# A change to a kernel

A Trainium2 kernel in raw Bass. Each change is traced through the code before it is run; then its result is given, and at the end why.

## The inputs

From the reference program:

~~~python
D_MODEL = 1024
BATCH = 1
SEQ = 256
DEPTH = 2
HEAD_DIM = 64
ROPE_THETA = 10000.0
RET_HEADS = 4
RET_DK = 64
RET_DV = 64
RET_CHUNK = 128
SWA_Q_HEADS = 6
SWA_KV_HEADS = 2
SWA_WINDOW = 128
SWA_BLOCK = 128
MLA_HEADS = 6
MLA_Q_RANK = 384
MLA_KV_RANK = 256
MLA_NOPE = 64
MLA_ROPE = 32
MLA_V = 64
MLA_BLOCK = 128
RET_W = RET_HEADS * RET_DV
SWA_W = SWA_Q_HEADS * HEAD_DIM
MLA_W = MLA_HEADS * MLA_V
D_MIX = RET_W + SWA_W + MLA_W
IN_SIZES = (
    RET_HEADS * RET_DK,
    RET_HEADS * RET_DK,
    RET_W,
    RET_W,
    SWA_Q_HEADS * HEAD_DIM,
    SWA_KV_HEADS * HEAD_DIM,
    SWA_KV_HEADS * HEAD_DIM,
    MLA_Q_RANK,
    MLA_KV_RANK,
    MLA_ROPE,
)
IN_COLS = sum(IN_SIZES)
N_EXPERTS = 16
N_GROUPS = 4
EXPERTS_PER_GROUP = N_EXPERTS // N_GROUPS
TOP_K = 2
D_EXPERT = 256
DEEPNORM_ALPHA = (2 * DEPTH) ** 0.25
DEEPNORM_BETA = (8 * DEPTH) ** -0.25
LN_EPS = 1e-5
RMS_EPS = 1e-6
NEG_INF = -1e30
N_HEADS = 8
N_KV_HEADS = 2
GQA_GROUP = N_HEADS // N_KV_HEADS
def setup_inputs(seed=0):
    out = dict(first_inputs(seed))
    for name, value in second_inputs(seed + 1).items():
        if name != "x":
            out[name + "_2"] = value
    return out
def setup_inputs(seed=0):
    import zlib
    import numpy as np
    out = dict(_drawn_inputs(seed))
    spreads = {}
    factors = {'ret_gn_w': 8.0,
     'swa_sinks': 8.0,
     'mla_q_norm_w': 5.607,
     'mla_kv_norm_w': 5.541,
     'b_gate_2': 8.0,
     'attn_sink_2': 23.925}
    for name, (base, spread) in spreads.items():
        noise = np.random.default_rng([zlib.crc32(name.encode()), seed]).standard_normal(out[name].shape)
        drawn = base * np.exp(spread * noise) if base else spread * noise
        out[name] = __import__('jax').numpy.asarray(drawn.astype(out[name].dtype))
    for name, factor in factors.items():
        out[name] = (out[name] * factor).astype(out[name].dtype)
    return out
~~~

## The kernel

This version passes the check below. Parts that the changes do not touch are left out, as marked.

~~~python
import numpy as np
import concourse.bass as bass
from concourse import mybir
from contextlib import ExitStack
F32 = mybir.dt.float32
F32R = mybir.dt.float32r
I32 = mybir.dt.int32
ACT = mybir.ActivationFunctionType
ALU = mybir.AluOpType
AX = mybir.AxisListType
P = 128
T = 256
NC = T // P
D = 1024
DK = D // P
# ... lines 16 to 27 left out
NE, FE = 16, 256
# ... lines 29 to 34 left out
RING = 3
# ... lines 36 to 63 left out
def _constants():
    f = np.float32
    parts = []
    def put(name, a):
        a = np.ascontiguousarray(a, dtype=f).reshape(P, -1)
        CONST[name] = (sum(p.shape[1] for p in parts), a.shape[1])
        parts.append(a)
    def rotary(theta, d):
        inv = (f(theta) ** (-np.arange(0, d, 2, dtype=f) / f(d))).astype(f)
        ang = np.arange(T, dtype=f)[:, None] * inv[None]
        by_chunk = lambda t: t.reshape(NC, P, d // 2).transpose(1, 0, 2)
        return by_chunk(np.cos(ang)), by_chunk(np.sin(ang))
# ... lines 76 to 92 left out
    common = sum(p.shape[1] for p in parts)
# ... lines 94 to 99 left out
    for w in POOLS:
        lo, hi = np.clip(t - w // 2, 0, T), np.clip(t + w // 2, 0, T)
        s = np.arange(T)[:, None]
        mats.append(np.where((s >= lo) & (s < hi), 1.0 / (hi - lo), 0.0) - (s == t))
    second = np.stack(mats, 1).reshape(NC, P, len(POOLS), T).transpose(1, 0, 2, 3).reshape(P, -1)
    first = np.pad(first, ((0, 0), (0, second.shape[1] - first.shape[1])))
    return np.concatenate([np.concatenate(parts, 1), first, second], 1).astype(f), common, second.shape[1]
# ... lines 107 to 117 left out
def job_table(jobs):
    at, count, release = {}, {}, []
    for n, (name, signal) in enumerate(jobs):
        at.setdefault(name, n)
        count[signal] = count.get(signal, 0) + 1
        release.append((signal, count[signal]))
# ... lines 124 to 131 left out
    def __init__(self, sem, per_layer, first=0):
        self.sem, self.per_layer, self.first = sem, per_layer, first
    def after(self, l, n):
        return l * self.per_layer + (n + self.first)
def program(nc, a, out):
    ctx = ExitStack()
    with ctx:
        def sb(name, shape, dt=F32):
            return ctx.enter_context(nc.sbuf_tensor("sb_" + name, shape, dt))
        def signal(name, per_layer=0, first=0):
            return Signal(ctx.enter_context(nc.semaphore(name)), per_layer, first)
        with ExitStack() as dense:
            ring = lambda name, dt: [dense.enter_context(nc.sbuf_tensor(f"sb_{name}{i}", [P, SLAB], dt)) for i in range(RING)]
            raw, whi, wlo = ring("raw", F32), ring("whi", F32R), ring("wlo", F32R)
        slabs = [sb(f"moe{i}", [P, SLAB]) for i in range(3 * RING)]
        x = sb("x", [P, NC, D])
        op_hi = sb("op_hi", [P, DK, T], F32R)
        op_lo = sb("op_lo", [P, DK, T], F32R)
        lat_hi = sb("lat_hi", [P, 5, T], F32R)
# ... lines 151 to 157 stand in the diff
        rows_of = sb("rows_of", [COLS + 2 * DK * DEPTH, P])
        cols = sb("cols", [P, COLS])
        cur1 = sb("cur1", [P, 7])
        cur2 = sb("cur2", [P, 28])
        sinks = sb("sinks", [P, DEPTH, SWH])
        sinks2 = sb("sinks2", [P, DEPTH, AH])
        nsink = sb("nsink", [P, 2 * AH])
        rbias = sb("rbias", [P, 16])
        poolw = sb("poolw", [P, 4, P])
        half = sb("half", [P, 16])
        rw = sb("rw", [P, DK * NE + 16])
        small = sb("small", [P, 512])
        overflow = sb("overflow", [P, 1], I32)
        pick = sb("pick", [P, 3 * P], F32R)
# ... lines 172 to 176 left out
        unit_work = sb("unit_work", [P, 2 * NC * FE])
        xT = sb("xT", [P, DK, T])
        with ExitStack() as taken:
            xs_hi, xs_lo = (taken.enter_context(nc.sbuf_tensor("sb_" + name, [P, NC, DK, P], F32R)) for name in ("xs_hi", "xs_lo"))
        xT2, sums_of = sb("xT2", [P, DK, T]), sb("sums_of", [P, NC, D])
        in_slot = sb("in_slot", [P, NC, NE, CAP], F32R)
# ... lines 183 to 186 left out
        xg = sb("xg", [P, 2, DK, 8 * CAP])
# ... lines 188 to 230 left out
        normed = proj[:, :, GB:GB + D]
# ... lines 232 to 271 left out
        TPB = 4
        HB, AB = 4, 6
        def by_quarter(ch, h, k):
            return bank[(6, 7, 0, 1)[2 * h + k // 2]][:, (k % 2) * P:(k % 2) * P + P]
        def ybank(ch, n):
            return bank[2 * ch + n]
        def gather_bank(k):
            return bank[(5, 6, 7, 4, 5, 6, 7, 5)[k]]
        def late_bank(k):
# ... lines 281 to 287 stand in the diff
        rw_summed, rw_total, rw_centred = signal("rw_summed"), signal("rw_total"), signal("rw_centred")
        first_hi, first_lo = signal("first_hi"), signal("first_lo")
        part_hi, part_lo = signal("part_hi"), signal("part_lo")
        first_ss, first_rstd = signal("first_ss"), signal("first_rstd")
        moe_in = [signal(f"moe_in{i}", 16 * moe_uses(i)) for i in range(MOE_RING + MOE_FIRST)]
        F = {}
        for name, n, first in (
            ("x_ready", 4, 2), ("cols", 1, 0), ("cur", 1, 0), ("opT", 8, 0), ("op_hi", 4, 0), ("op_lo", 4, 0),
            ("blk_c0", 5, 0), ("proj", 10, 0), ("ss_raw", 4, 0), ("ssq", 1, 0), ("rstd", 1, 0), ("latT", 3, 0),
# ... lines 297 to 308 left out
        ):
            F[name] = signal("f_" + name, n, first)
# ... lines 311 to 320 left out
        ):
            G[name] = signal("g_" + name, n, first)
        final_ss, final_rstd = signal("final_ss"), signal("final_rstd")
        final_scaled, final_a, final_d = signal("final_scaled"), signal("final_a"), signal("final_d")
# ... lines 325 to 328 left out
        def split_hi(act, raw_count, number, slot, first=HALF, second=HALF, parts=(0, 1)):
            for i, (r, h) in enumerate(halves((raw[slot], whi[slot]), first, second)):
                if i not in parts:
                    continue
                if i == 0:
                    act.wait_ge(slab_done.sem, number + 1)
                act.wait_ge(raw_in[slot][i].sem, raw_count)
                nc.scalar.activation(h, r, ACT.Copy).then_inc(hi_made.sem, 1)
        def split_lo(dve, number, slot, first=HALF, second=HALF, parts=(0, 1), on=nc.vector):
            for i, (r, h, o) in enumerate(halves((raw[slot], whi[slot], wlo[slot]), first, second)):
                if i not in parts:
                    continue
                dve.wait_ge(hi_made.sem, number * 2 + (i + 1))
                on.tensor_tensor(o, r, h.bitcast(F32), ALU.subtract).then_inc(lo_made.sem, 1)
        def products(ps, hi, lo, wh, wl, first, last):
            nc.tensor.matmul(ps, hi, wh, start=first, stop=False)
            nc.tensor.matmul(ps, hi, wl, start=False, stop=False)
            return nc.tensor.matmul(ps, lo, wh, start=False, stop=last)
        def moe_done(engine, l, s, layers_ago=0):
            done = F["done_b" if s % 2 else "done_a"]
            engine.wait_ge(done.sem, done.after(l, s // 2 + 1 - layers_ago * (MOE // 2)))
# ... lines 350 to 360 left out
        def _(sp):
# ... lines 362 to 365 left out
            def load(number, slot, pieces, at_once=False):
                if at_once:
                    sp.wait_ge(lo_made.sem, number * 2 + 2)
                for i in (1, 0) if at_once else (0, 1):
                    if not at_once:
                        sp.wait_ge(lo_made.sem, number * 2 + (i + 1))
# ... lines 372 to 387 left out
            for l in range(DEPTH):
# ... lines 389 to 407 left out
                for i, name in enumerate(("ln1_g", "ln1_b")):
                    sp.wait_ge(F["x_ready"].sem, F["x_ready"].after(l, 0))
                    sp.dma_start(table[:, i, :], a[name][bass.ds(l, 1), :].to_broadcast([P, D])).then_inc(F["table"].sem, 16)
# ... lines 411 to 429 left out
                for i in range(RING):
                    number = slab_number(0, S1, l, S1 - RING + i)
                    expert_slab(MOE_FIRST + RAW_SLOT[i], lambda: sp.wait_ge(lo_made.sem, number * 2 + (2 + 2 * RING)))
                for s in range(MOE_FIRST):
                    number = slab_number(0, S1, l, S1_OUT)
                    expert_slab(s, lambda: sp.wait_ge(slab_done.sem, number + (1 + RING)))
                for i in range(RING):
                    number = slab_number(0, S1, l, S1 - RING + i)
                    expert_slab(MOE_FIRST + WHI_SLOT[i], lambda: sp.wait_ge(slab_done.sem, number + (1 + RING)))
                    expert_slab(MOE_FIRST + WLO_SLOT[i], lambda: None)
                expert_slab(MOE_FIRST + XT_SLOT, lambda: sp.wait_ge(F["logit"].sem, F["logit"].after(l, 8)))
                for i, name in enumerate(("ln2_g", "ln2_b")):
                    sp.wait_ge(F["ln1"].sem, F["ln1"].after(l, 4))
                    sp.dma_start(table[:, i, :], a[name][bass.ds(l, 1), :].to_broadcast([P, D])).then_inc(F["table"].sem, 16)
# ... lines 444 to 448 left out
            def ffn(l, j0, w1, w3, w2):
                def up(number, j, u):
                    for h in range(2):
# ... lines 452 to 454 left out
                        load(number + h, slot, up_pieces(l, w1, w3, h, u, slot))
                def down(number, j, u):
                    slot = j % RING
                    v = raw[slot][:, :].rearrange("p (k n) -> p k n", n=D)
                    s = w2[bass.ds(l, 1), bass.ds(u * FE, FE), :].rearrange("l (k p) n -> p (l k) n", p=P)
                    load(number, slot, [(v[:, i:i + 1, :], s[:, i:i + 1, :]) for i in range(2)])
                up(slab_number(BASE2, S2, l, j0), j0, 0)
                with sp.Fori(1, NU2) as u:
                    if j0 == 0:
                        moe_done(sp, DEPTH, last_use(RAW_SLOT[2]), 1)
                    j = u * 3 + (j0 - 1)
                    up(slab_number(BASE2, S2, l, j), j0 + 2, u)
                    down(slab_number(BASE2, S2, l, j + 2), j0 + 4, u - 1)
                j = j0 + 3 * NU2 - 1
                down(slab_number(BASE2, S2, l, j), j, NU2 - 1)
            for l in range(DEPTH):
# ... lines 471 to 477 left out
                sp.dma_start(table[:, :, :].rearrange("p b d -> p (b d)"), a["b_gate_2"][bass.ds(l, 1), :].to_broadcast([P, 2 * D])).then_inc(G["bgate"].sem, 16)
# ... lines 479 to 489 left out
                if l == DEPTH - 1:
                    sp.wait_ge(G["gate_in"].sem, G["gate_in"].after(l, 8))
                    sp.dma_start(table[:, 0, :], a["final_norm_2"].rearrange("(o n) -> o n", o=1).to_broadcast([P, D])).then_inc(block2_in.sem, 16)
                ffn(l, S2_FFN2, a["ffn2_w1_2"], a["ffn2_w3_2"], a["ffn2_w2_2"])
            for ch in range(NC):
                for nh, done in enumerate((final_a, final_d) if ch == 0 else (final_d, final_a)):
                    sp.wait_ge(done.sem, ch + 1)
                    cols_of = slice(512 * nh, 512 * nh + 512)
                    sp.dma_start(out[0, ch * P:ch * P + P, cols_of], normed[:, ch, cols_of]).then_inc(stored.sem, 16)
            sp.wait_ge(stored.sem, 64)
# ... lines 500 to 506 stand in the diff
            pool.sem_inc(F["done_b"].sem, MOE // 2)
            nc.gpsimd.memset(rw[:, DK * NE:], 0.0)
            small_loads = (
                (const[:, P:COMMON], a["constants"][:, P:COMMON]),
                (sinks[:].rearrange("p l h -> p (l h)"), a["swa_sinks"].rearrange("(o l) h -> o (l h)", o=1).to_broadcast([P, DEPTH * SWH])),
                (sinks2[:].rearrange("p l h -> p (l h)"), a["attn_sink_2"].rearrange("(o l) h -> o (l h)", o=1).to_broadcast([P, DEPTH * AH])),
                (rbias[:], a["router_bias"].rearrange("(o n) -> o n", o=1).to_broadcast([P, 16])),
                (rw[:, 0:DK * NE].rearrange("p (k n) -> p k n", k=DK), a["router_w"].rearrange("(k p) n -> p k n", p=P)),
            )
# ... lines 516 to 519 left out
            for name, n in VECTORS1 + VECTORS2 + NORM1:
                pool.dma_start(rows_of[r:r + DEPTH * n, :], a[name].rearrange("l (k p) -> (l k) p", p=P)).then_inc(cols_in.sem, 16)
                r += DEPTH * n
            for dst, src in small_loads:
                pool.dma_start(dst, src).then_inc(small_in.sem, 16)
            pool.wait_ge(small_in.sem, 16 * len(small_loads))
            pool.sem_inc(set_up.sem, 1)
            pool.wait_ge(lo_made.sem, 2 * S1_UQ + 2 * RING)
            pool.dma_start(per_block[:], a["constants"][:, COMMON:COMMON + PER_BLOCK]).then_inc(block_in.sem, 16)
            def rotate(x1, x2, cos, sin, t1, t2):
# ... lines 530 to 532 left out
                pool.drain()
                tt(x1, x1, cos, ALU.mult)
                tt(x2, x2, cos, ALU.mult)
                pool.drain()
                tt(x1, x1, t2, ALU.subtract)
                tt(x2, x2, t1, ALU.add)
                pool.drain()
            def heads(view, h, d, tab, n):
                return view.rearrange("p (h d) -> p h d", d=d)
            for l in range(DEPTH):
# ... lines 543 to 549 left out
                pool.drain()
# ... lines 551 to 563 left out
                pool.drain()
# ... lines 565 to 575 left out
                for n in range(4):
                    if n == 1:
                        for h in range(2):
                            pool.wait_ge(F["xs_hi"].sem, F["xs_hi"].after(l, h + 1))
                            lo, hi = (t[:, 0, 4 * h:4 * h + 4, :] for t in (xs_lo, xs_hi))
                            v = x[:, 0, 512 * h:512 * h + 512].rearrange("p (q j) -> p j q", j=4)
                            nc.gpsimd.tensor_tensor(lo, v, hi.bitcast(F32), ALU.subtract).then_inc(F["xs_lo0"].sem, 1)
                    if n == 2:
                        moe_done(pool, l, last_use(WLO_SLOT[1]))
                        pool.wait_ge(lo_made.sem, 2 * RING + 2 * slab_number(0, S1, l + 1, 1) + 1)
                        split_lo(pool, slab_number(0, S1, l + 1, 1), 1, parts=(1,), on=nc.gpsimd)
# ... lines 587 to 601 left out
            for l in range(DEPTH):
# ... lines 603 to 611 left out
                    rotate(qk[:, :, 0:8], qk[:, :, 8:16], *tabs, *tmp)
                    src = proj[:, ch, AK:AK + 128].rearrange("p (g d) -> p g d", g=AG)
                    for e in range(2):
                        nc.gpsimd.tensor_copy(ak2[:, ch, :, e, :], src)
                pool.drain()
                pool.sem_inc(G["rot"].sem, 1)
                rms(l, 2)
            for ch in range(NC):
                pool.wait_ge(final_ss.sem, ch + 1)
# ... lines 621 to 627 stand in the diff
            def slab_ready(number):
                pe.wait_ge(lo_made.sem, number * 2 + 2 * (1 + RING))
            def tile(slot, n, half, k, c0, width):
                o = (k * n if k < half else HALF + (k - half) * n) + c0
                return whi[slot][:, o:o + width], wlo[slot][:, o:o + width]
            def tile_pair(slot, k):
                return (t[slot][:, :].rearrange("p (i k n) -> p i k n", i=2, n=FE)[:, :, k, :] for t in (whi, wlo))
            def slab(number, slot, n, tiles, dst, opening, closing, c0_signal=None, hi=op_hi, lo=op_lo, before=None, paired=False, first_half=False):
                if not first_half:
                    slab_ready(number)
                for ch in range(NC):
                    for k, t in enumerate(tiles):
# ... lines 640 to 643 left out
                        if first_half and ch == 0 and k == 1:
                            pe.wait_ge(lo_made.sem, number * 2 + (1 + 2 * RING))
                        if first_half and ch == 0 and k == len(tiles) // 2:
                            slab_ready(number)
                        tok = slice(ch * P, ch * P + P)
                        w = tile_pair(slot, k) if paired else tile(slot, n, (len(tiles) + 1) // 2, k, 0, n)
                        i = products(dst(ch), hi[:, t, tok], lo[:, t, tok], *w,
                                     opening and k == 0, closing and k == len(tiles) - 1)
# ... lines 652 to 664 left out
            def slabs_by_chunk(number, slot, dst, c0_signal, before, paired, hi_ready=None):
                for ch in range(NC):
                    for s in range(2):
                        at = (slot + s) % RING
                        if ch == 0:
                            slab_ready(number + s)
# ... lines 671 to 687 left out
                            i.then_inc(slab_done.sem, 1)
                    if ch == 0:
                        i.then_inc(c0_signal.sem, 1)
            def unit_up(number, slot, h_signal, before, paired):
                slab(number, slot, 512, range(0, 4), lambda ch: bank[HB + ch][:, :], True, False, before=before, paired=paired)
                slab(number + 1, (slot + 1) % RING, 512, range(4, 8), lambda ch: bank[HB + ch][:, :], False, True, h_signal, before=before, paired=paired)
            def unit_transposes(S, l, before, n):
                pe.wait_ge(S["a"].sem, S["a"].after(l, 2 * n))
                for f in range(2):
# ... lines 697 to 703 stand in the diff
                    final = m == len(parts) - 1
                    if final and between is not None:
                        between()
# ... lines 707 to 721 stand in the diff
            by_chunk, by_half = ((0, 0), (0, 1), (1, 0), (1, 1)), ((0, 0), (1, 0), (0, 1), (1, 1))
            def units(S, l, base, per_layer, j0, count, n0, before, parts, between=None, paired=True):
                num = lambda j: slab_number(base, per_layer, l, j)
                if l == 0 and j0 == 0:
# ... lines 726 to 738 stand in the diff
                unit_transposes(S, l, 0, n0 + count)
                unit_down(S, l, num(j + 2), (j0 + 4) % RING, n0 + count - 1, by_chunk[2:4])
                unit_down(S, l, num(j + 3), (j0 + 5) % RING, n0 + count, parts, True, last_hi, last_lo, S["y_part"], between=between)
            class Jobs:
                def __init__(self, S, l, release):
                    self.S, self.l, self.release, self.n = S, l, release, 0
                def take(self):
                    n, self.n = self.n, self.n + 1
                    if n >= 4:
                        name, count = self.release[n - 4]
                        wait(self.S, name, self.l, count)
                    return bank[4 + n % 4]
                def done(self, i):
                    i.then_inc(self.S["job"].sem, 1)
            def transposed_tiles(jobs, tiles):
                for o in range(0, len(tiles), 2):
# ... lines 755 to 759 left out
                    jobs.done(i)
            far = []
            for l in range(DEPTH):
                jobs = Jobs(F, l, RELEASE1)
                num = lambda j: slab_number(0, S1, l, j)
# ... lines 765 to 779 left out
                def block1(b, j, before=None, halves=range(2), first_half=False):
                    n = BLOCKS1[b][1]
                    at = 2 * (b % 2)
                    for h in halves:
                        slab(num(j + h), (j + h) % RING, n, range(4 * h, 4 * h + 4), lambda ch: bank[at + ch][:, 0:n],
# ... lines 785 to 791 left out
                else:
                    slabs_by_chunk(num(0), 0, lambda ch: bank[ch][:, :], F["blk_c0"], x_ready((0, DK - 2), (0, DK - 1)), False,
                                   lambda: wait(F, "op_hi", l, 1))
                block1(1, 2)
                pe.wait_ge(cols_in.sem, 16 * (len(VECTORS1) + len(VECTORS2) + len(NORM1)))
# ... lines 797 to 807 left out
                for h in range(2):
                    slab(num(S1_UQ + h), (S1_UQ + h) % RING, 288, range(3), lambda ch: bank[2 + 4 * h + ch][:, 0:288], True, True, None, lat_hi, lat_lo)
                for h in range(2):
                    slab_ready(num(S1_UKV + h))
# ... lines 812 to 827 left out
                def softmax_scores(q, k, group, width):
                    for qc, kc in ((0, 0), (1, 0), (1, 1)):
# ... lines 830 to 832 left out
                        jobs.done(i)
                def probs_transposed(S, group, s, nseg, nh):
                    wait(S, "probs", l, group + 1)
                    for seg in range(nseg):
# ... lines 837 to 839 left out
                        jobs.done(i)
                def head_outputs(pairs, value, probs, tiles):
                    for o in range(0, len(tiles), 2):
# ... lines 843 to 849 left out
                        jobs.done(i)
# ... lines 851 to 857 left out
                for qc, kc in ((0, 0), (1, 0), (1, 1)):
                    both = jobs.take(), jobs.take()
                    for n in range(3):
                        for g, b in enumerate(both):
                            i = nc.tensor.matmul(b[:, n * P:n * P + P], swa_q(2 * n + g, qc), swa_k(2 * n + g, kc), start=True, stop=True)
                            if n == 2:
                                jobs.done(i)
# ... lines 865 to 882 left out
                for pair in range(RH // 2):
# ... lines 884 to 887 left out
                    for e, b in enumerate(both):
                        jobs.done(nc.tensor.matmul(b[:, T:T + P], k[e][:, P:T], q[e][:, P:T], start=True, stop=True))
# ... lines 890 to 900 left out
                jobs.done(i)
                for g in range(2):
# ... lines 903 to 906 left out
                    for seg in range(3):
# ... lines 908 to 910 left out
                        jobs.done(i)
# ... lines 912 to 917 left out
                slab_ready(num(S1_OUT))
                for tiles, ready in (((2, 3), 2), ((0, 1), 5)):
                    wait(F, "mix_lo", l, ready)
                    for ch in range(NC):
                        for t in tiles:
                            tok = slice(ch * P, ch * P + P)
                            i = products(ybank(ch, 0)[:, :], op_hi[:, t, tok], op_lo[:, t, tok], *tile(S1_OUT % RING, 512, 2, t, 0, 512), False, False)
                i.then_inc(slab_done.sem, 1)
                slab(num(S1_OUT + 1), (S1_OUT + 1) % RING, 512, range(4), lambda ch: ybank(ch, 1)[:, :], False, False)
# ... lines 927 to 935 left out
                for ch in range(NC):
                    for nh in range(2):
                        if ch == 0:
                            slab_ready(num(S1_OUT + 2 + nh))
# ... lines 940 to 943 left out
                        for k in range(4):
                            tok = slice(ch * P, ch * P + P)
                            i = products(ybank(ch, nh)[:, :], op_hi[:, 4 + k, tok], op_lo[:, 4 + k, tok],
# ... lines 947 to 973 left out
                def count(out, last):
# ... lines 975 to 977 left out
                count(b[:, NE:2 * NE], before).then_inc(F["ranked"].sem, 1)
                count(bank[5][:, 0:NE], ones).then_inc(F["counted"].sem, 1)
# ... lines 980 to 1007 left out
                done = ("done_a", "done_b")
                def pair_up(p):
# ... lines 1010 to 1013 left out
                    for h in range(2):
                        w = expert_slabs(up_slab(p, h))
                        for k in range(4):
# ... lines 1017 to 1020 left out
                            for e, r in enumerate(streams):
# ... lines 1022 to 1024 left out
                                if k == 3:
                                    i.then_inc(F[done[e]].sem, 1)
# ... lines 1027 to 1037 left out
                    i.then_inc(F["slot"].sem, 1)
# ... lines 1039 to 1053 left out
                def pair_down(p):
# ... lines 1055 to 1058 left out
                    for nh in range(2):
                        if p:
                            wait(F, "y_lo", l, 2 * p - 1 + nh)
                        for f in range(2):
                            for e, r in enumerate(streams):
                                o = D * f + 512 * nh
                                i = nc.tensor.matmul(bank[6 + nh][r, :], pair_aT[:, p % 2, f, CAP * e:CAP * e + CAP], w[e][:, o:o + 512], start=f == 0, stop=f == 1)
                                if f == 1:
                                    i.then_inc(F[done[e] if nh else ("y0_a", "y0_b")[e]].sem, 1)
                def scatter(p, ch, nh):
                    wait(F, "y_lo", l, 2 * p + nh + 1)
                    hi, lo = (y[:, 512 * nh:512 * nh + 512] for y in pair_y[p])
                    to = of_slot[p][:, ch * P:ch * P + P]
                    nc.tensor.matmul(ybank(ch, nh)[:, :], to, hi, start=False, stop=False)
                    i = nc.tensor.matmul(ybank(ch, nh)[:, :], to, lo, start=False, stop=p == PAIRS - 1)
                    if p == PAIRS - 1:
                        i.then_inc(F["y"].sem, 1)
                def all_up(p):
                    if p:
                        wait(F, "aT_out", l, p)
                    for h in range(2):
                        w = expert_slabs(up_slab(p, h))
                        for e in range(2):
# ... lines 1082 to 1085 left out
                            i.then_inc(F[done[e]].sem, 1)
# ... lines 1087 to 1093 left out
                def all_down(p):
                    w = expert_slabs(down_slab(p))
                    wait(F, "aT_out", l, p + 1)
                    for e in range(2):
                        for ch in range(NC):
                            for nh in range(2):
                                for f in range(2):
                                    o = D * f + 512 * nh
                                    i = nc.tensor.matmul(ybank(ch, nh)[:, :], all_aT[:, p % 2, e, f * T + ch * P:f * T + ch * P + P], w[e][:, o:o + 512],
                                                         start=False, stop=p == PAIRS - 1 and e == 1 and f == 1)
                        i.then_inc(F[done[e]].sem, 1)
# ... lines 1105 to 1132 left out
                def general():
# ... lines 1134 to 1148 left out
                    pe.drain()
                    pe.sem_inc(F["y"].sem, 4)
                    pe.sem_inc(F["gathered"].sem, DK)
                    pe.sem_inc(F["slot"].sem, PAIRS)
# ... lines 1153 to 1159 left out
            for l in range(DEPTH):
                jobs = Jobs(G, l, RELEASE2)
                num = lambda j: slab_number(BASE2, S2, l, j)
# ... lines 1163 to 1178 left out
                def pairs_ready(n0, banks=None, part=None):
                    def before(ch, t):
                        if ch == 0 and t % 2 == 0:
                            wait(G, "op_lo", l, n0 + t // 2 + 1)
# ... lines 1183 to 1192 left out
                def block2(b, j, at, before=None):
                    for h in range(2):
                        slab(num(j + h), (j + h) % RING, 512, range(4 * h, 4 * h + 4), lambda ch: bank[at + ch][:, :],
                             h == 0, h == 1, G["q_c0"] if h else None, before=before)
                block2(0, S2_Q, 0, pairs_ready(4, TPB, 2))
                slab(num(S2_KV), S2_KV % RING, 256, range(8), lambda ch: bank[2 + ch][:, 0:256], True, True, G["q_c0"])
# ... lines 1199 to 1204 left out
                def scores2(*segs):
                    for qc, kc in segs:
                        both = jobs.take(), jobs.take()
                        for n in range(4):
                            for g, b in enumerate(both):
# ... lines 1210 to 1212 left out
                                if n == 3:
                                    jobs.done(i)
# ... lines 1215 to 1222 left out
                for o in range(0, 4, 2):
# ... lines 1224 to 1229 left out
                    jobs.done(i)
                def probs2(g):
                    wait(G, "probs", l, g + 1)
                    for seg in range(4):
# ... lines 1234 to 1236 left out
                        jobs.done(i)
# ... lines 1238 to 1240 left out
                for o in range(0, 4, 2):
# ... lines 1242 to 1244 left out
                    jobs.done(i)
# ... lines 1246 to 1250 left out
                pool_branch = lambda nh: slab(num(S2_BR + nh), (S2_BR + nh) % RING, 512, range(4), lambda ch: ybank(ch, nh)[:, :], True, True,
# ... lines 1252 to 1291 left out
                for i in range(4):
                    h, nh = i // 2, i % 2
                    hi, lo = ((lat_hi, lat_lo), (op_hi, op_lo))[h]
# ... lines 1295 to 1306 left out
        def _(act):
# ... lines 1308 to 1314 left out
            def units_hi(S, l, base, per_layer, j0, count, n0, col, more=True, second=lambda: None):
                num = lambda j: slab_number(base, per_layer, l, j)
# ... lines 1317 to 1320 left out
                def silu(u, last_slab, chunks=range(NC)):
                    for ch in chunks:
                        if ch == 0:
                            wait(S, "h_c0", l, u + (n0 + 1))
# ... lines 1325 to 1349 left out
            def operand_hi_c(S, l, n0, banks, order=((0, 0), (0, 1), (1, 0), (1, 1)), hi=op_hi):
                for n, (ch, h) in enumerate(order):
                    wait(S, "opT", l, n0 + n + 1)
                    nc.scalar.activation(hi[:, 4 * h:4 * h + 4, ch * P:ch * P + P], bank[banks + 2 * ch + h][:, :].rearrange("p (k t) -> p k t", k=4),
                                         ACT.Copy).then_inc(S["op_hi"].sem, 1)
            for l in range(DEPTH):
# ... lines 1356 to 1364 left out
                def copies(dst, n0, count0):
                    for n, (d, rows, width) in enumerate(dst):
                        wait(F, "job", l, n0 + n + 1)
                        nc.scalar.activation(d, bank[4 + (n0 + n) % 4][0:rows, 0:width], ACT.Copy).then_inc(F["copied"].sem, 1)
# ... lines 1369 to 1407 left out
                for n, (c0, w) in enumerate(((CQ, 384), (CKV, 256))):
                    for ch in range(NC):
                        act.drain()
# ... lines 1411 to 1459 left out
                act.drain()
# ... lines 1461 to 1478 left out
                def sums_out(ch, nh):
# ... lines 1480 to 1483 left out
                    nc.scalar.activation(sums_of[:, ch, 512 * nh:512 * nh + 512], ybank(ch, nh)[:, :], ACT.Copy).then_inc(F["sums_out"].sem, 1)
# ... lines 1485 to 1538 left out
                with act.Else():
                    act.sem_inc(F["xT2"].sem, 4)
                    for p in range(PAIRS):
# ... lines 1542 to 1546 left out
                        for e, r in enumerate((slice(0, CAP), slice(CAP, P))):
                            parts = bank[5][r, :].rearrange("p (c n e) -> p c n e", c=4, e=NE)[:, 0::3, 0:2, 2 * p + e]
# ... lines 1549 to 1555 left out
            for l in range(DEPTH):
                def squares(stage):
                    for ch in range(NC):
                        act.drain()
                        if stage == 0:
                            wait(G, "x_ready", l, 0)
                        nc.scalar.activation(proj[:, ch, GA:GA + D], x[:, ch, :], ACT.Square, accum_out=ss_raw2[:, ch:ch + 1]).then_inc(G["ss_raw"].sem, 1)
# ... lines 1563 to 1573 left out
                if l == 0:
                    for n in range(4):
# ... lines 1576 to 1583 left out
                        if h == 1:
                            nc.scalar.activation(proj[:, ch, GA:GA + D], x[:, ch, :], ACT.Square, accum_out=ss_raw2[:, ch:ch + 1]).then_inc(G["ss_raw"].sem, 1)
# ... lines 1586 to 1607 left out
                def copies(dst, n0):
                    for n, (d, width) in enumerate(dst):
                        wait(G, "job", l, n0 + n + 1)
                        nc.scalar.activation(d, bank[4 + (n0 + n) % 4][:, 0:width], ACT.Copy).then_inc(G["copied"].sem, 1)
# ... lines 1612 to 1675 left out
            def square(part, ch, o, n, to):
                act.wait_ge(G["x_ready"].sem, G["x_ready"].after(DEPTH - 1, 8 + part))
                act.drain()
# ... lines 1679 to 1688 left out
        def _(dve):
# ... lines 1690 to 1696 left out
            def slab_is_done(number):
                dve.wait_ge(slab_done.sem, number + 1 + RING)
            def units_lo(S, l, base, per_layer, j0, count, n0, col):
                def ahead(j_fixed, u, parts=(0, 1)):
                    split_lo(dve, l * per_layer + u * 3 + (base + j_fixed), j_fixed % RING, parts=parts)
                def activations(u, chunks=range(NC)):
                    for ch in chunks:
                        wait(S, "sg", l, u * 2 + (2 * n0 + ch + 1))
                        stt(out=av[:, ch, :], in0=bank[HB + ch][:, FE:2 * FE], scalar=col(u, ch), in1=sg[:, ch, :],
                            op0=ALU.mult, op1=ALU.mult).then_inc(S["a"].sem, 1)
                def lo_part(n, to=act_lo, hi=act_hi):
                    wait(S, "a_hi", l, n)
                    tt(to.rearrange("p f t -> p (f t)"), bank[AB][:, :],
                       hi.rearrange("p f t -> p (f t)").bitcast(F32), ALU.subtract).then_inc(S["a_lo"].sem, 1)
# ... lines 1711 to 1726 left out
            def operand_lo_c(S, l, n0, banks, order=((0, 0), (0, 1), (1, 0), (1, 1)), hi=op_hi, lo=op_lo):
                for n, (ch, h) in enumerate(order):
                    wait(S, "op_hi", l, n0 + n + 1)
# ... lines 1730 to 1752 left out
            for l in range(DEPTH):
                if l == 0:
                    for h, (made, lo) in enumerate(((first_hi, first_lo), (hi_made, lo_made))):
                        dve.wait_ge(made.sem, 1)
                        tile_of = slice(512 * h, 512 * h + 512)
                        tt(wlo[0][:, tile_of], raw[0][:, tile_of], whi[0][:, tile_of].bitcast(F32), ALU.subtract).then_inc(lo.sem, 1)
# ... lines 1759 to 1767 left out
                dve.drain()
# ... lines 1769 to 1771 left out
                dve.wait_ge(set_up.sem, 1)
                if l == 0:
# ... lines 1774 to 1779 left out
                    dve.drain()
# ... lines 1781 to 1801 left out
                def maxima(group):
                    b = group % 2
                    dve.drain()
# ... lines 1805 to 1809 left out
                    if group < 2:
                        dve.drain()
# ... lines 1812 to 1814 left out
                        dve.drain()
                        tt(by(dsink[:, o:o + 6]), m, ns, ALU.subtract).then_inc(F["negm"].sem, 1)
                def probs(group):
# ... lines 1818 to 1820 left out
                    if group < 2:
                        tt(rsum[:, o:o + 6], rsum[:, o:o + 6], es[:, o:o + 6], ALU.add)
                        dve.drain()
                    nc.vector.reciprocal(rden[:, o:o + 6], rsum[:, o:o + 6])
                    dve.drain()
# ... lines 1826 to 1870 left out
                dve.drain()
                ts(gn[:, 0:8], gn[:, 0:8], 1.0 / HD, None, ALU.mult)
                dve.drain()
                tt(heads(rot1), o, by_head(0), ALU.subtract).then_inc(F["ret_out"].sem, 1)
                dve.drain()
                tt(rot2, rot1, rot1, ALU.mult)
                dve.drain()
                nc.vector.tensor_reduce(gn[:, 8:16], heads(rot2), axis=AX.X, op=ALU.add)
                dve.drain()
# ... lines 1880 to 1882 left out
                dve.drain()
# ... lines 1884 to 1891 left out
                def layer_norm(n0, there, done, between=None, last=None):
                    wait(F, "table", l, 16 * (n0 + 2))
                    for ch in range(NC):
# ... lines 1895 to 1899 left out
                        dve.drain()
                        nc.vector.bn_aggr(mv[:, ch, :], stats[:, ch, :])
                        dve.drain()
# ... lines 1903 to 1907 left out
                        dve.drain()
                        wait(F, "ln_rstd", l, n0 + ch + 1)
# ... lines 1910 to 1912 left out
                        for nh in range(2):
                            v, cols_of = x[:, ch, 512 * nh:512 * nh + 512], slice(512 * nh, 512 * nh + 512)
                            stt(out=v, in0=v, scalar=lrstd[:, ch:ch + 1], in1=table[:, 1, cols_of],
                                op0=ALU.mult, op1=ALU.add).then_inc(F[done].sem, 1)
# ... lines 1917 to 1933 left out
                def token_lo(ch, h):
                    wait(F, "xs_hi", l, 2 * ch + h + 1)
                    lo, hi = (t[:, ch, 4 * h:4 * h + 4, :] for t in (xs_lo, xs_hi))
                    v = x[:, ch, 512 * h:512 * h + 512].rearrange("p (q j) -> p j q", j=4)
                    tt(lo, v, hi.bitcast(F32), ALU.subtract).then_inc(F["xs_lo"].sem, 1)
                wait(F, "routed", l, 1)
                def step(i):
                    dve.drain()
# ... lines 1942 to 1953 left out
                by_chunk = lambda t: t.rearrange("p (c g) -> p c g", c=NC)
# ... lines 1955 to 1964 left out
                dve.drain()
# ... lines 1966 to 1982 left out
                dve.drain()
# ... lines 1984 to 1988 left out
                dve.drain()
# ... lines 1990 to 1996 left out
                def down_lo(p, nh):
                    wait(F, "y_hi", l, 2 * p + nh + 1)
                    hi, lo = (y[:, 512 * nh:512 * nh + 512] for y in pair_y[p])
                    tt(lo, bank[6 + nh][:, :], hi.bitcast(F32), ALU.subtract).then_inc(F["y_lo"].sem, 1)
# ... lines 2001 to 2048 left out
            for l in range(DEPTH):
# ... lines 2050 to 2059 left out
                def mean_squares(stage):
                    wait(G, "ss_raw", l, 2 * stage + 2)
                    ts(ss2, ss_raw2[:, 0:2], 1.0 / D, RMS_EPS, ALU.mult, ALU.add).then_inc(G["ss"].sem, 1)
                def ffn_residual(run, last_slab, order, parts):
                    for m in parts:
# ... lines 2065 to 2070 left out
                        stt(out=v, in0=ybank(ch, nh)[:, :], scalar=0.5, in1=v, op0=ALU.mult, op1=ALU.add).then_inc(G["x_ready"].sem, 1)
                by_chunk, by_half = ((0, 0), (0, 1), (1, 0), (1, 1)), ((0, 0), (1, 0), (0, 1), (1, 1))
                column = lambda u, ch: rms2[:, ch:ch + 1]
                num = lambda j: slab_number(BASE2, S2, l, j)
# ... lines 2075 to 2100 left out
                def gate_in(b):
                    for ch in range(NC):
# ... lines 2103 to 2107 left out
                        stt(out=proj[:, ch, GA + o:GA + o + 512], in0=bank[(2 if b % 2 == 0 else 0) + ch][:, :], scalar=rms2[:, ch:ch + 1],
                            in1=table[:, o // D, o % D:o % D + 512], op0=ALU.mult, op1=ALU.add).then_inc(G["gate_in"].sem, 1)
# ... lines 2110 to 2117 left out
                def maxima(g):
                    dve.drain()
# ... lines 2120 to 2122 left out
                    dve.drain()
# ... lines 2124 to 2126 left out
                    dve.drain()
                    tt(by(dsink[:, o:o + 8]), m, ns, ALU.subtract).then_inc(G["negm"].sem, 1)
                def probs(g):
# ... lines 2130 to 2132 left out
                    dve.drain()
                    nc.vector.reciprocal(rden[:, o:o + 8], rsum[:, o:o + 8])
                    dve.drain()
# ... lines 2136 to 2185 left out
                def summed(nh):
                    dve.drain()
# ... lines 2188 to 2218 left out
                if l < DEPTH - 1:
# ... lines 2220 to 2222 left out
                    number = num(S2 - 1)
# ... lines 2224 to 2234 left out
            for m in range(4):
# ... lines 2236 to 2239 left out
                dve.drain()
                scaled(m // 2, m % 2)
                if m == 2:
                    squared(1)
                    ts(ss2[:, 0:1], ss_raw2[:, 0:1], 1.0 / D, RMS_EPS, ALU.mult, ALU.add).then_inc(final_ss.sem, 1)
            squared(3)
            stt(out=ss2[:, 1:2], in0=ss_raw2[:, 2:3], scalar=1.0 / D, in1=ss2[:, 1:2], op0=ALU.mult, op1=ALU.add).then_inc(final_ss.sem, 1)
# ... lines 2247 to 2266 left out
~~~

## The check

Each version is built for the chip and then run in the instruction-level simulator with its race detector on. The run must end, and the outputs must be finite and agree with the reference within bounds. A version can fail by a data race, a semaphore race, a deadlock, NaN or inf, wrong values, a read of memory that it has not written, or a refusal by the build. The simulator fills memory that was never written with NaN and refuses most reads of bytes that still belong to an earlier tile.

## Change 1, to the kernel above

~~~diff
--- before.py
+++ after.py
@@ -151,7 +151,6 @@
         lat_lo = sb("lat_lo", [P, 5, T], F32R)
         act_hi, act_lo = lat_hi[:, 0:2, :], lat_lo[:, 0:2, :]
         last_hi, last_lo = lat_hi[:, 2:4, :], lat_lo[:, 2:4, :]
-        zero = sb("zero", [1, 512], F32R)
         const = sb("const", [P, COMMON])
         per_block = sb("per_block", [P, PER_BLOCK])
         table = sb("table", [P, 2, D])
@@ -281,7 +280,7 @@
             return bank[(6, 7, 6)[k] if k < 3 else 5]
         x_in = [signal(f"x_in{ch}") for ch in range(NC)]
         ident_in, block_in, block2_in = signal("ident_in"), signal("block_in"), signal("block2_in")
-        cols_in, small_in, zero_set, set_up = signal("cols_in"), signal("small_in"), signal("zero_set"), signal("set_up")
+        cols_in, small_in, set_up = signal("cols_in"), signal("small_in"), signal("set_up")
         stored = signal("stored")
         raw_in = [[signal(f"raw_in{i}_{half}") for half in range(2)] for i in range(RING)]
         hi_made, lo_made, slab_done = signal("hi_made"), signal("lo_made"), signal("slab_done")
@@ -500,7 +499,6 @@
         @block.gpsimd
         def _(pool):
             nc.gpsimd.memset(half[:], -0.5)
-            nc.gpsimd.memset(zero[:].bitcast(F32), 0.0).then_inc(zero_set.sem, 1)
             pool.sem_inc(lo_made.sem, 2 * RING)
             pool.sem_inc(slab_done.sem, RING)
             pool.sem_inc(F["done_a"].sem, MOE // 2)
@@ -621,7 +619,6 @@
                 nc.gpsimd.tensor_tensor(rms2[:, ch:ch + 1], ss2[:, ch:ch + 1], half[:, 0:1], ALU.pow).then_inc(final_rstd.sem, 1)
         @block.tensor
         def _(pe):
-            pe.wait_ge(zero_set.sem, 1)
             pe.wait_ge(ident_in.sem, 16)
             def wait(S, name, l, n):
                 pe.wait_ge(S[name].sem, S[name].after(l, n))
@@ -697,7 +694,7 @@
                     for ch in range(NC):
                         i = nc.tensor.transpose(bank[AB][:, f * T + ch * P:f * T + ch * P + P], av[:, ch, f * P:f * P + P], ident)
                 i.then_inc(S["aT"].sem, 1)
-            def unit_down(S, l, number, slot, n, parts, closing=False, hi=act_hi, lo=act_lo, ends=None, done=True, between=None):
+            def unit_down(S, l, number, slot, n, parts, closing=False, hi=act_hi, lo=act_lo, ends=None, done=True, between=None, opening=False):
                 pe.wait_ge(S["a_lo"].sem, S["a_lo"].after(l, n))
                 slab_ready(number)
                 for m, (ch, nh) in enumerate(parts):
@@ -707,15 +704,11 @@
                     for k in range(2):
                         tok = slice(ch * P, ch * P + P)
                         i = products(ybank(ch, nh)[:, :], hi[:, k, tok], lo[:, k, tok],
-                                     *tile(slot, D, 1, k, 512 * nh, 512), False, closing and k == 1)
+                                     *tile(slot, D, 1, k, 512 * nh, 512), opening and k == 0, closing and k == 1)
                     if ends is not None and not final:
                         i.then_inc(ends.sem, 1)
                 if done:
                     i.then_inc(slab_done.sem, 1)
-            def open_sums():
-                for ch in range(NC):
-                    for nh in range(2):
-                        nc.tensor.matmul(ybank(ch, nh)[:, :], zero[0:1, 0:P], zero[0:1, :], start=True, stop=False)
             def open_residual(ch, halves_of=range(2)):
                 for nh in halves_of:
                     nc.tensor.matmul(ybank(ch, nh)[:, :], c("alpha"), x[:, ch, 512 * nh:512 * nh + 512], start=True, stop=False)
@@ -726,13 +719,15 @@
                     slabs_by_chunk(num(0), 0, lambda ch: bank[HB + ch][:, :], S["h_c0"], before, paired)
                 else:
                     unit_up(num(j0), j0 % RING, S["h_c0"], before, paired)
-                open_sums()
                 unit_transposes(S, l, 0, n0 + 1)
-                with pe.Fori(1, count - 1) as u:
+                def middle(u, opening=False):
                     j = u * 3 + (j0 - 1)
                     unit_up(num(j), (j0 + 2) % RING, S["h_c0"], None, paired)
-                    unit_down(S, l, num(j + 2), (j0 + 4) % RING, u + n0, by_chunk)
+                    unit_down(S, l, num(j + 2), (j0 + 4) % RING, u + n0, by_chunk, opening=opening)
                     unit_transposes(S, l, 0, u + (n0 + 1))
+                middle(1, True)
+                with pe.Fori(2, count - 1) as u:
+                    middle(u)
                 j = j0 + 3 * count - 4
                 unit_up(num(j), (j0 + 2) % RING, S["h_c0"], None, paired)
                 unit_down(S, l, num(j + 2), (j0 + 4) % RING, n0 + count - 1, by_chunk[0:2], done=False)
~~~

### Trace

1. The diff, hunk by hunk.
   - Removes SBUF tensor `zero`, [1, 512] F32R, 2 KiB per partition.
   - Removes semaphore `zero_set`.
   - Removes the GpSimd memset of `zero` and its increment.
   - Removes `pe.wait_ge(zero_set.sem, 1)` at the head of the TensorE stream.
   - Gives `unit_down` a trailing parameter `opening=False`.
   - Passes `opening and k == 0` as `first` in place of `False`, and deletes `open_sums`, which wrote banks 0 to 3 through `ybank`.
   - In `units`, drops the call of `open_sums()`, turns the loop body into `middle(u, opening)`, calls `middle(1, True)`, and starts the loop at 2.

2. SBUF layout. Everything allocated after `zero` moves down by 2048 bytes. The printed overlapping areas (`dense` against `moe{i}`, and `xs_hi`/`xs_lo` against `xT2`/`sums_of`) are each laid out wholly before or wholly after `zero`. The second pair is 2 × 2·8·128·4 = 16384 bytes against 8·256·4 + 2·1024·4 = 16384 bytes, and both move together. 2048 is a multiple of 4, so element alignment holds. Closed.

3. The removed wait and increment. Does the TensorE wait on `zero_set` also carry an order for some other buffer? The increment sat on the memset of `zero`, and the one GpSimd instruction printed before it is `nc.gpsimd.memset(half[:], -0.5)`. A printed reader of `half` is GpSimd's own `pow`, which is on the same engine and uses the same partitions, so core k reads what core k wrote. TensorE still waits on `ident_in` before its first work. The `lo_made`, `slab_done` and `done_*` increments that follow are unconditional `sem_inc`s and keep their amounts. No printed line still names `zero_set` or `zero`. Whether an omitted line does cannot be read here.

4. The new flag, operand by operand. `products(ps, hi, lo, wh, wl, first, last)` issues `start=first` on `hi·wh` only; the next two have `start=False`. The call passes `hi, lo, *tile(...)`, which is two weight views, then the two flags, so `opening and k == 0` lands on `first` and `closing and k == 1` on `last`. With opening set and k = 0, the first of three matmuls starts the group and the other two accumulate; at k = 1 `first` is False and all three accumulate.

5. Coverage of the start. `ybank(ch, n)` is `bank[2 * ch + n]`, so `by_chunk` = (0,0), (0,1), (1,0), (1,1) visits banks 0, 1, 2, 3 once each. Output width is 512 fp32 = 2 KiB, one whole bank; the stationary operand `hi[:, k, tok]` has 128 columns, so all 128 partitions are written. The Trainium skill's PSUM page says a `first_mm` matmul clears the bits of the whole bank in the quadrants it writes and overwrites its own outputs. No second group shares any of these banks during the part, so no partial sum is lost by a later start. Old contents of the bank, including NaN, are overwritten rather than added.

6. Is `middle(1, True)` the earliest writer of the sums? Before it, the printed lines of `units` issue the first up product into `bank[HB + ch]`, banks 4 and 5, and `unit_transposes` into `bank[AB]`, bank 6. Within `middle(1)`, `unit_up` writes banks 4 and 5 again, then `unit_down` opens banks 0 to 3. No down product precedes it, since the first unit's activations are consumed exactly there, with n = 1 + n0.

7. The loop by hand. Does the peel repeat or drop a unit? The old loop ran u = 1 to count − 2: SP's `Fori(1, NU2)` followed by a tail `down(..., NU2 - 1)` shows the end is exclusive. The tail uses j = j0 + 3·count − 4, which is u·3 + j0 − 1 at u = count − 1, so it is the next unit. New: `middle(1)` gives j = j0 + 2, slots (j0+2)%3 and (j0+4)%3, down n = n0 + 1, transposes n = n0 + 2.
   - u = 2: j = j0 + 5, slot (j0+5)%3 = (j0+2)%3, n = n0 + 2.
   - u = count − 2: j = j0 + 3·count − 7, n = n0 + count − 2.
   The sequence is 1, 2, …, count − 2, unchanged for count ≥ 4. The value of count is in omitted lines; count = 2 would have made the old loop empty, and nothing printed suggests that.

8. Semaphore arithmetic with a constant u. `slab_number` and `Signal.after` receive Python integers here, as they do in the tail and in `unit_transposes(S, l, 0, n0 + 1)`. `slab_ready` waits on `number * 2 + 2 * (1 + RING)`, an integer. `slab_done` is incremented in `unit_down` under `done=True`, the default that `middle` keeps, so trip 1 still raises it once per slab and SP, ScalarE and VectorE see the same counts. Their own loops are untouched and need no matching trip structure.

9. Ordering of banks 0 to 3 against earlier readers. The old opening ran right after the first up product, with no wait of its own. The new first write happens later in the same TensorE stream, after the waits on `a` and `a_lo` and after more slab waits, so every wait that preceded the old opening also precedes the new one. The skill states that MATMULs start and complete in program order. `open_sums` had no `then_inc`, so no consumer counted it. Is a reader of the sums able to come earlier? `y_part` is raised only in the closing `unit_down`, still after all opened groups.

10. Neighbours of the removed matmuls. After removal, the up product is followed directly by `unit_transposes`, which begins with its own wait on `S["a"]` and writes bank 6; the zero matmuls never protected that bank. `middle` takes `paired`, `num`, `j0` and `by_chunk` from its enclosing scope, all bound in the `units` signature or before it.

11. Other callers of `unit_down`. The closing call passes `closing, hi, lo, ends` by position and `between` by keyword; `opening` is last in the signature, so nothing shifts. The tail's split down products use `opening=False` and accumulate onto banks opened at u = 1. Values equal the earlier 0 + sum.

12. Weighing. The riskiest new access is the `start=True` product on banks 0 to 3 at u = 1; it is closed by `opening and k == 0` together with one full bank per part and `middle(1, True)` preceding every other down product. What remains is only omitted text: another use of `zero` or `open_sums`, or a count below 4. The forecast is that the version passes.

Verdict before the run: it passes the check (chance of passing: 93 in 100).

### Result

The version failed with a data race.

~~~text
RaceCondition: Single-core race (core 0)
READ(sb_half) without proper synchronization with prior op WRITE(sb_half) which is Pool instruction #5, but this READ is only synchronized with Pool instructions through #4.
Prior Instruction I-902 :  PL Memset out=[dt.float32@sb_half_set:[[16, 128], [1, 16]]] mode=Const constant=3204448256 
Current Instruction I-931 :  PL TensorTensor wait:S[f_ssq]>=1 out=[dt.float32@sb_small_set+4:[[512, 128], [1, 4]]] in=[dt.float32@sb_small_set:[[512, 128], [1, 4]], dt.float32@sb_half_set:[[16, 128], [1, 4]]] op=AluOpType.pow  update:S[f_rstd]++1
~~~

## Trying a fix

The message names a Pool read of `sb_half` by the `pow` that waits for `f_ssq`, against the Pool memset of `sb_half`, Pool instruction #5; that read is ordered only through #4. Before the change, the memset of `zero` followed that of `half` and raised `zero_set`. TensorE waited for it, and its later work likely carried that order through `f_ssq` back to Pool. Deleting the increment and `pe.wait_ge(zero_set.sem, 1)` cut this path. Step 3 took same engine and same partitions as enough, but the read still needs the write's completion. A repair must order that completion before every reader. A drain directly after the memset does so ahead of the first `pow`, the final `pow` and the initial `sem_inc`s; one place covers all readers, without `zero` or another semaphore.

~~~diff
--- before.py
+++ after.py
@@ -500,4 +500,5 @@
         def _(pool):
             nc.gpsimd.memset(half[:], -0.5)
+            pool.drain()
             pool.sem_inc(lo_made.sem, 2 * RING)
             pool.sem_inc(slab_done.sem, RING)
~~~

The drain waits for the memset of `half` to finish before Pool goes on, as the drains in `rotate` do between dependent Pool instructions, so every later `pow` is ordered after it. It waits on no other engine, so it adds no deadlock, and no count or allocation changes. The remaining risk is a second fault that this message hid, in the peeled trip or in an order once carried by `zero_set`; both look unlikely. Chance of passing: 90 in 100.

The patched version passed the check.

The run confirms that completing the memset of `half` before later Pool work settles the reported race; the patched version was not run on a chip. The drain supplies the missing order at the write itself and keeps the whole change. It gives up the overlap of that memset with the Pool lines behind it. That the old order reached Pool through TensorE and `f_ssq` is a guess at left-out lines, as the try's "likely" marks.

## Why change 1 failed

For the checker, sharing the Pool queue does not order a write before a read; the message supplies this rule. The `pool.sem_inc` lines behind the memset could not supply the order either: the Trainium skill's PSUM page says that an increment on a trailing sequencer instruction is no completion signal.

Before the change, the increment attached to the `zero` memset, together with TensorE's wait for it, likely protected the earlier memset too.

Likely only the checker objects: the write and the read of `sb_half` both cover all 128 partitions (the read takes 4 of the 16 columns), so each Q7 core reads what it wrote itself, and the skill's GPSIMD page names the hazard for a different core's partitions. If so, the drain supplies an order that the checker asks for and that a chip likely does not need.

The trace in hindsight. Step 3 went wrong. It asked the right question, whether the wait on `zero_set` orders another buffer, named `half`, and closed with "which is on the same engine and uses the same partitions, so core k reads what core k wrote". That argues about silicon cores. It assumed without checking that the race detector accepts Pool program order.

The printed code hints otherwise: `rotate` puts `pool.drain()` between Pool operations that depend on each other, such as `tt(x1, x1, cos, ALU.mult)` and `tt(x1, x1, t2, ALU.subtract)`. Step 3 also checked the `sem_inc` amounts but not whether they report completion of the memset. The reported reader stands in left-out lines; the printed final `pow`, which reads `half[:, 0:1]`, has the same form.

Step 9 says that every wait that preceded the old opening also precedes the new one; that overlooks the deleted `pe.wait_ge(zero_set.sem, 1)`. Step 12 inherits the error by ranking the `start=True` products as riskiest and by saying that only omitted text remains. The opening and loop-peel steps are not contradicted: the patched version keeps them.

To carry over. When a deleted instruction carried a semaphore increment, check which earlier writes on that engine its completion also covered. For a later Pool read of such a write, look for a drain or an engine-attached increment and wait, not just queue order.
